# A change to a kernel

A Trainium2 kernel in Tile for eight cores. Each change is traced through the code before it is run; then its result is given, and at the end why.

## The inputs

From the reference program:

~~~python
D_MODEL = 1024
BATCH = 1
SEQ = 256
DEPTH = 2
GRID_W = 64
CTX_LEN = 256
N_HEADS = 16
QK_NOPE = 64
QK_ROPE = 32
ROPE_FREQS = QK_ROPE // 4
V_HEAD = 64
Q_LORA = 256
KV_LORA = 128
ROPE_THETA = 10000.0
ATTN_DIM = N_HEADS * V_HEAD
SM_SCALE = (QK_NOPE + QK_ROPE) ** -0.5
Q_BLOCK = 128
F_GROUPS = 4
F_GROUP_DIM = 128
FOURIER_DIM = F_GROUPS * F_GROUP_DIM
OFF_KV = Q_LORA
OFF_KR = OFF_KV + KV_LORA
OFF_F = OFF_KR + QK_ROPE
OFF_G = OFF_F + FOURIER_DIM
IN_COLS = OFF_G + 2 * D_MODEL
D_FF = 2816
N_EXPERTS = 8
TOP_K = 2
D_FF_EXPERT = 3584
N_DENSE = (DEPTH + 1) // 2
N_MOE = DEPTH // 2
ALPHA = (2 * DEPTH) ** 0.25
BETA = (8 * DEPTH) ** -0.25
LN_EPS = 1e-6
RMS_EPS = 1e-6
kernel_name = "hybrid_mla_fnet_moe_diffusion_block"
_drawn_inputs = setup_float32
def setup_float32(seed: int = 0) -> dict:
    key = jax.random.key(0)
    ks = jax.random.split(key, 32)
    def nrm(k, shape, scale):
        return jax.random.normal(k, shape, jnp.float32) * scale
    D = D_MODEL
    return {
        "x": nrm(ks[0], (BATCH, SEQ, D), 1.0),
        "c": nrm(ks[1], (BATCH, D), 1.0),
        "ctx": nrm(ks[2], (BATCH, CTX_LEN, D), 1.0),
        "c_ctx": nrm(ks[3], (D,), 1.0),
        "w_mod": nrm(ks[4], (DEPTH, D, 6 * D), 0.5 * D ** -0.5),
        "b_mod": nrm(ks[5], (DEPTH, 6 * D), 0.02),
        "w_in": nrm(ks[6], (DEPTH, D, IN_COLS), D ** -0.5),
        "g_q": 1.0 + nrm(ks[7], (DEPTH, Q_LORA), 0.02),
        "w_uq": nrm(ks[8], (DEPTH, Q_LORA, N_HEADS * (QK_NOPE + QK_ROPE)), Q_LORA ** -0.5),
        "g_kv": 1.0 + nrm(ks[9], (DEPTH, KV_LORA), 0.02),
        "w_uk": nrm(ks[10], (DEPTH, KV_LORA, N_HEADS * QK_NOPE), KV_LORA ** -0.5),
        "w_uv": nrm(ks[11], (DEPTH, KV_LORA, N_HEADS * V_HEAD), BETA * KV_LORA ** -0.5),
        "w_ao": nrm(ks[12], (DEPTH, ATTN_DIM, D), ATTN_DIM ** -0.5),
        "w_fo": nrm(ks[13], (DEPTH, FOURIER_DIM, D), BETA * FOURIER_DIM ** -0.5),
        "w_out": nrm(ks[14], (DEPTH, D, D), BETA * D ** -0.5),
        "ln1_g": 1.0 + nrm(ks[15], (DEPTH, D), 0.02),
        "ln1_b": nrm(ks[16], (DEPTH, D), 0.02),
        "ln2_g": 1.0 + nrm(ks[17], (DEPTH, D), 0.02),
        "ln2_b": nrm(ks[18], (DEPTH, D), 0.02),
        "w_ff_gate": nrm(ks[19], (N_DENSE, D, D_FF), D ** -0.5),
        "w_ff_up": nrm(ks[20], (N_DENSE, D, D_FF), BETA * D ** -0.5),
        "w_ff_down": nrm(ks[21], (N_DENSE, D_FF, D), BETA * D_FF ** -0.5),
        "w_router": nrm(ks[22], (N_MOE, D, N_EXPERTS), D ** -0.5),
        "b_router": nrm(ks[23], (N_MOE, N_EXPERTS), 0.01),
        "w_e_gate": nrm(ks[24], (N_MOE, N_EXPERTS, D, D_FF_EXPERT), D ** -0.5),
        "w_e_up": nrm(ks[25], (N_MOE, N_EXPERTS, D, D_FF_EXPERT), BETA * D ** -0.5),
        "w_e_down": nrm(ks[26], (N_MOE, N_EXPERTS, D_FF_EXPERT, D), BETA * D_FF_EXPERT ** -0.5),
    }
def setup_float32(seed=0):
    import zlib
    import numpy as np
    out = dict(_drawn_inputs(seed))
    spreads = {}
    factors = {'ctx': 8.0,
     'c_ctx': 8.0,
     'b_mod': 8.0,
     'g_q': 8.0,
     'w_uq': 8.0,
     'g_kv': 8.0,
     'w_uk': 8.0,
     'w_uv': 6.343,
     'w_ao': 6.248,
     'b_router': 57.254}
    for name, (base, spread) in spreads.items():
        noise = np.random.default_rng([zlib.crc32(name.encode()), seed]).standard_normal(out[name].shape)
        drawn = base * np.exp(spread * noise) if base else spread * noise
        out[name] = __import__('jax').numpy.asarray(drawn.astype(out[name].dtype))
    for name, factor in factors.items():
        out[name] = (out[name] * factor).astype(out[name].dtype)
    return out
def setup_inputs():
    return {k: jnp.asarray(v).astype(jnp.bfloat16) for k, v in setup_float32(0).items()}
~~~

## The kernel

This version passes the check below. Parts that the changes do not touch are left out, as marked.

~~~python
import ml_dtypes
import numpy as np
import concourse.bass as bass
from concourse import mybir
CORES = ("core_a", "core_b", "hbm")
BF = mybir.dt.bfloat16
F16 = mybir.dt.float16
F32 = mybir.dt.float32
ALU = mybir.AluOpType
ACTF = mybir.ActivationFunctionType
AX = mybir.AxisListType
D = 1024
ALPHA = 4 ** 0.25
SM = 96 ** -0.5
EPS = 1e-6
GROUPS = [list(range(8))]
NRING = 12
def input_shard_spec():
    return {
        "x": (None, CORES, None),
        "ctx": (None, CORES, None),
        "w_mod": (None, None, CORES),
        "w_uq": (None, None, CORES),
        "w_uk": (None, None, CORES),
        "w_uv": (None, None, CORES),
# ... lines 26 to 34 stand in the diff
    pos = np.stack([n // 64, n % 64], 1).astype(np.float64)
    inv = 1.0 / (10000.0 ** (np.arange(8) / 8.0))
    ang = pos[:, :, None] * inv
    cos, sin = np.cos(ang), np.sin(ang)
    tab = np.zeros((128, 8, 2, 32), np.float32)
    tab[0:64] = 1.0
    for a in range(2):
        for h in range(2):
            for f in range(8):
                for rep in (0, 32):
                    row = rep + a * 16 + h * 8 + f
                    tab[row, :, 0, :] = cos[:, a, f].reshape(8, 32)
                    tab[64 + row, :, 0, :] = (sin if h else -sin)[:, a, f].reshape(8, 32)
    return tab.reshape(128, 512)
def _dft_tables():
    n = np.arange(256)
    ang = 2 * np.pi * np.outer(n, n) / 256
    t = np.concatenate([np.cos(ang), np.sin(ang)], 1) / 16.0
    t = t.reshape(8, 32, 512).transpose(1, 0, 2)
    seq = np.concatenate([t, t], 0).astype(np.float16)
    d = np.arange(128)
    ang = 2 * np.pi * np.outer(d, d) / 128
    cd = np.stack([np.cos(ang), -np.sin(ang)], 0) / np.sqrt(128.0)
    cd = cd.reshape(2, 2, 64, 128).transpose(2, 1, 0, 3)
    return seq.reshape(64, 8 * 512), np.ascontiguousarray(cd).reshape(64, 512).astype(np.float16)
def kernel(tc, ins, outs):
    nc = tc.nc
    V, S, G, PE, SP = nc.vector, nc.scalar, nc.gpsimd, nc.tensor, nc.sync
    out = outs[0]
    rope_d = nc.inline_tensor(_rope_tables(), name="rope_tab")
# ... lines 65 to 74 stand in the diff
    kind_d = nc.inline_tensor(np.tile(np.kron(np.eye(2), np.ones((1, 32))), (2, 1)).astype(np.float16), name="kind_tab")
    id16_d = nc.inline_tensor(np.eye(128, dtype=np.float16), name="id16_tab")
    with tc.sbuf_pool(name="cst", bufs=1) as cp, tc.sbuf_pool(name="ring", bufs=NRING) as rp, \
            tc.sbuf_pool(name="wk", bufs=1) as wp, tc.psum_pool(name="ps", bufs=8) as pp, \
# ... lines 79 to 85 stand in the diff
        nbufs = {"p16": 3, "f2k": 6, "pT0": 2, "pT1": 2}
        def wt(shape, dt, name, bufs=1):
            tag = shared.get(name, name)
            return wp.tile(shape, dt, name=name, tag=tag, bufs=nbufs.get(tag, bufs))
        vra = cp.tile([96, 128], BF, name="vra")
        G.dma_start(out=vra[:], in_=ins["b_mod"].rearrange("l (k p) -> (l k) p", p=128))
        vrb = cp.tile([70, 128], BF, name="vrb")
        for j, nm in enumerate(["ln1_g", "ln1_b", "ln2_g", "ln2_b"]):
            G.dma_start(out=vrb[16 * j:16 * j + 16, :], in_=ins[nm].rearrange("l (k p) -> (l k) p", p=128))
        G.dma_start(out=vrb[64:68, :], in_=ins["g_q"].rearrange("l (k p) -> (l k) p", p=128))
# ... lines 96 to 103 stand in the diff
        id16 = cp.tile([128, 128], F16, name="id16")
        S.dma_start(out=id16[:], in_=id16_d[:, :])
        xin = wt([64, D], BF, "xin")
        S.dma_start(out=xin[0:32, :], in_=ins["x"][0])
        S.dma_start(out=xin[32:64, :], in_=ins["ctx"][0])
        wtan = cp.tile([1, 1], F32, name="wtan")
        V.memset(wtan[:], 0.0)
        S.activation(out=wtan[:], in_=wtan[:], func=ACTF.Tanh)
        idb = cp.tile([128, 128], BF, name="idb")
        pend, hold, depth = [], [], [4]
        def wdma(out, in_):
            d = SP.dma_start(out=out, in_=in_)
            if len(pend) >= depth[0]:
                tc.add_manual_dep(d.ins, pend[-depth[0]].ins.name,
                                  mybir.DependencyInfo(mybir.DependencyClass.Sync, mybir.DependencyReason.DATA), reason="depth")
            if hold:
                tc.add_manual_dep(d.ins, hold.pop().name, mybir.DependencyInfo(mybir.DependencyClass.Sync, mybir.DependencyReason.DATA), reason="hold")
            pend.append(d)
        def ring(name):
            return rp.tile([128, 4096], BF, tag="ring", name=name)
        class Halves:
            def __init__(self, name, src, ncol, k=8):
                self.t = []
                s_ = src.rearrange("(k p) c -> p k c", p=128)
                for i in range(0, k, 4):
                    t = ring(f"{name}{i}")[:, 0:4 * ncol].rearrange("p (k c) -> p k c", k=4)
                    for j in range(4):
                        wdma(out=t[:, j, :], in_=s_[:, i + j, :])
                    self.t.append(t)
# ... lines 133 to 135 left out
        mixc = wp.tile([128, 4096], BF, tag="mixc", name="mixc")
        rope = mixc[:, 0:1024].bitcast(F32)
        krw = mixc[:, 1024:2048].rearrange("p (k c) -> p k c", k=8)
        vpad = [[mixc[:, 2048 + 1024 * hl + 512 * h:2560 + 1024 * hl + 512 * h].bitcast(F16).rearrange("p (j d) -> p j d", j=4)
                 for h in range(2)] for hl in range(2)]
        tab = wp.tile([128, 4096], BF, tag="tab", name="tab")
# ... lines 142 to 148 left out
        def load_layer(l, w, part):
            win = ins["w_in"][l]
            if part == 1:
# ... lines 152 to 156 left out
                if l == 0:
                    wdma(out=seqt, in_=seq_d[:, :].rearrange("p (r n) -> p r n", r=8))
                w["fo"] = Halves(f"fo{l}", ins["w_fo"][l], 1024, k=4)
                return w
            if part == 2:
                w["ao"] = Halves(f"ao{l}", ins["w_ao"][l], 1024)
                w["out"] = Halves(f"ou{l}", ins["w_out"][l], 1024)
                return w
            w["a"] = Halves(f"wa{l}", win[:, 0:928], 928)
            uqr = wp.tile([128, 2, 192], BF, tag="uqr", name=f"uqr{l}")
            wdma(out=uqr[:], in_=ins["w_uq"][l].rearrange("(k p) c -> p k c", p=128))
            ukr = wp.tile([128, 2, 128], BF, tag="ukr", name=f"ukr{l}")
            wdma(out=ukr[:, 0, :], in_=ins["w_uk"][l])
            wdma(out=ukr[:, 1, :], in_=ins["w_uv"][l])
            w["uqr"], w["ukr"] = uqr, ukr
            return w
        class Pair:
            def __init__(self, name, srcs, n):
                self.t = []
                for i in range(2):
                    t = ring(f"{name}{i}")[:, 0:8 * n].rearrange("p (k g c) -> p k g c", k=4, g=2)
                    for j in range(0, 4, 2):
                        for g, s_ in enumerate(srcs):
                            wdma(out=t[:, j:j + 2, g, :], in_=s_.rearrange("(k p) c -> p k c", p=128)[:, 4 * i + j:4 * i + j + 2, :])
                    self.t.append(t)
            def __getitem__(self, key):
                _, k, g, c = key
                return self.t[k // 4][:, k % 4, g, c]
        wm = [load_mod(0), None]
        W0 = {}
        for part in range(3):
            load_layer(0, W0, part)
        wm[1] = load_mod(1)
        ffw = Pair("ffw", [ins["w_ff_gate"][0], ins["w_ff_up"][0]], 352)
# ... lines 191 to 199 stand in the diff
        br = cp.tile([32, 8], BF, name="br")
        SP.dma_start(out=br[:], in_=ins["b_router"][0:1, :].broadcast_to([32, 8]))
        picks = cp.tile([128, 256], F16, name="picks")
        SP.dma_start(out=picks[:], in_=pick_d[:, :])
        same = cp.tile([128, 128], F32, name="same")
        SP.dma_start(out=same[:], in_=same_d[:, :])
        oneb = cp.tile([128, 128], BF, name="oneb")
        V.memset(oneb[:], 1.0)
        ones = cp.tile([128, 3, 1], F32, name="ones")
        mhalf = cp.tile([128, 2], F32, name="mhalf")
        V.memset(mhalf[:], -0.5)
        ofull = cp.tile([128, 64], F32, name="ofull")
        V.memset(ofull[:], 1.0)
        onef = cp.tile([64, 128], F32, name="onef")
        V.memset(onef[:], 1.0)
        V.tensor_copy(out=idb[:], in_=id16[:])
        fw = cp.tile([64, 2, 96], F16, name="fw")
        V.memset(fw[:], 0.0)
        fm = cp.tile([64, 2], F32, name="fm")
# ... lines 219 to 221 left out
        pm = cp.tile([64, 2, 2, 4], F32, name="pm")
        V.memset(pm[:], 0.0)
        V.tensor_copy(out=pm[:, 1, :, 1], in_=fm[:])
        ftr = cp.tile([128, 2, 64], F16, name="ftr")
        V.memset(ftr[:], 0.0)
        SP.dma_start(out=ftr[96:100, 1, :], in_=kind_d[:, :])
        idf = cp.tile([128, 128], F32, name="idf")
        V.tensor_copy(out=idf[:], in_=id16[:])
# ... lines 230 to 237 left out
        p_ = pp.tile([128, 1024], BF, tag="b", name="ctp")
        PE.transpose(p_[:, 0:16], cr[:, :], idb[0:16, 0:16])
        ct = cp.tile([128, 2, 8], F32, name="ct")
        V.tensor_copy(out=ct[:], in_=p_[:, 0:16].rearrange("p (x k) -> p x k", x=2))
        cth = cp.tile([128, 2, 8], F32, name="cth")
        S.activation(out=cth[:], in_=ct[:], func=ACTF.Tanh, scale=0.5)
        V.scalar_tensor_tensor(out=ct[:], in0=cth[:], scalar=1.0, in1=ct[:], op0=ALU.add, op1=ALU.mult)
        V.tensor_scalar(out=ct[:], in0=ct[:], scalar1=0.5, scalar2=None, op0=ALU.mult)
        sc = cp.tile([128, 2, 2, 8], F16, name="sc")
        V.tensor_copy(out=sc[:, 0], in_=ct[:])
        V.tensor_tensor(out=sc[:, 1], in0=ct[:], in1=sc[:, 0], op=ALU.subtract)
        scv = sc[:].rearrange("p h x k -> p (h x) k")
        mod = [None, None]
        def do_mod(l):
# ... lines 252 to 257 left out
            own = wt([128, 6, 2], F32, f"modo{l}")
# ... lines 259 to 299 left out
        def lncst():
# ... lines 301 to 319 left out
            cs_ = cp.tile([128, 4, 8], F32, name="cs_")
            V.memset(cs_[:], 0.0)
            for i, (cz, cq, cm) in enumerate(lnc):
                V.tensor_reduce(out=cs_[:, i, 0:5], in_=cm[:].rearrange("p k c -> p c k"), axis=AX.X, op=ALU.add)
            lnc.append(cs_)
        def lnmean():
# ... lines 326 to 328 left out
            gm = cp.tile([64, 4, 8], F32, name="gm")
            V.tensor_copy(out=gm[:, :, 0:5], in_=p_[0:64, 0:32].rearrange("p (i c) -> p i c", i=4)[:, :, 0:5])
            lnc.append(gm)
        def stats(z, T, nz, nq, cz, cq, w0=0):
# ... lines 333 to 335 left out
            for h in range(2):
                z(h)
                S.activation(out=sq[:, 4 * h:4 * h + 4], in_=z.t[:, 4 * h:4 * h + 4], func=ACTF.Square)
# ... lines 339 to 341 left out
                    PE.matmul(p_[0:T, 0:nz], lhsT=z.t[:, k, :], rhs=cz(k), start=k == 0, stop=k == 7)
                for k in range(4 * h, 4 * h + 4):
                    PE.matmul(q_[0:T, 0:nq], lhsT=sq[:, k, :], rhs=cq(k), start=k == 0, stop=k == 7)
            st = wt([64, 8], F32, "lnst", bufs=2)
            V.tensor_copy(out=st[0:T, 0:nz], in_=p_[0:T, 0:nz])
            return st, q_
        def norm_z(z, bc, T, shift=ALU.subtract, E=V):
            xn = wt([128, 8, 64], F32, "xn", bufs=2)[:, :, 0:T]
            for h in range(2):
                ks = slice(4 * h, 4 * h + 4)
                E.tensor_tensor(out=xn[:, ks], in0=z[:, ks], in1=bc[:, 0, :].unsqueeze(1).broadcast_to([128, 4, T]), op=ALU.mult)
                E.tensor_tensor(out=xn[:, ks], in0=xn[:, ks], in1=bc[:, 1, :].unsqueeze(1).broadcast_to([128, 4, T]), op=shift)
            return xn
# ... lines 355 to 361 stand in the diff
            def __call__(self, h):
                pass
        def ln(z, T, nm):
            z = z if hasattr(z, "t") else Ready(z)
            one = lambda k: ones[:, 0, 0:1]
            st, q_ = stats(z, T, 1, 1, one, one)
            w = wt([64, 4], F32, "lnw", bufs=2)
            V.tensor_tensor(out=w[0:T, 0:1], in0=st[0:T, 0:1], in1=st[0:T, 0:1], op=ALU.mult)
            V.scalar_tensor_tensor(out=w[0:T, 0:1], in0=q_[0:T, 0:1], scalar=EPS, in1=w[0:T, 0:1], op0=ALU.add, op1=ALU.subtract)
            G.tensor_tensor(out=w[0:T, 1:2], in0=w[0:T, 0:1], in1=mhalf[0:T, 0:1], op=ALU.pow)
            V.tensor_tensor(out=w[0:T, 2:3], in0=st[0:T, 0:1], in1=w[0:T, 1:2], op=ALU.mult)
            return norm_z(z.t, bcast_rows([w[0:T, 1:2], w[0:T, 2:3]], T), T)
        def fold_vec(l, og, l2, csc, csh):
            fv = wt([128, 8, 128], F16, "fv")
            V.memset(fv[:], 0.0)
            fvv = fv[:, :, 0:96].rearrange("p k (c x j) -> p k c x j", c=3, j=4)[:, :, :, 0:2, :]
            vec = wt([128, 8, 2, 4], F32, "vec")
            for i in range(2):
                V.tensor_tensor(out=vec[:, :, :, i], in0=mod[l2][:, csc],
                                in1=vt[l][:, og + 8 * i:og + 8 * i + 8].unsqueeze(2).broadcast_to([128, 8, 2]), op=ALU.mult)
            V.tensor_copy(out=vec[:, :, :, 2], in_=mod[l2][:, csc])
            V.tensor_copy(out=vec[:, :, :, 3], in_=mod[l2][:, csh])
            for c in (0, 2):
                V.tensor_copy(out=fvv[:, :, c], in_=vec[:])
            V.tensor_tensor(out=fvv[:, :, 1], in0=vec[:], in1=fvv[:, :, 0], op=ALU.subtract)
            for c in range(2):
                V.tensor_copy(out=fv[:, :, 96 + 2 * c:98 + 2 * c], in_=fvv[:, :, c, :, 3])
            return fv
        def fold_rows(fv):
            rw = wt([128, 8, 128], F16, "rows")
            for h in range(2):
                p_ = ps("rw")
                for k in range(4):
                    PE.matmul(p_[:, 128 * k:128 * k + 128], lhsT=fv[:, 4 * h + k, :], rhs=id16[:], start=True, stop=True)
                S.copy(out=rw[:, 4 * h:4 * h + 4, :], in_=p_[:].rearrange("p (k c) -> p k c", k=4))
            return rw
        class LnPair:
            def __init__(self, z, nx, l, og, rw):
# ... lines 400 to 407 left out
                r, nm, nmu2 = c(1), c(2), c(8)
# ... lines 409 to 467 left out
        def affine(xn, l, og, T, nm, E=V):
# ... lines 469 to 492 left out
        def layer_mixer(l, X, modulated, W, hook=lambda n: None):
# ... lines 494 to 499 left out
            hT = wt([128, 8, 2, 64], F16, "hT")
# ... lines 501 to 531 left out
            else:
                prep_q(W)
                vec = fold_vec(0, 48, 0, 4, 3)
# ... lines 535 to 557 left out
            LAT = wt([128, 2, 4, 64], F16, "LAT")
            S.copy(out=LAT[:, 0], in_=L32[:])
            V.tensor_tensor(out=LAT[:, 1], in0=L32[:], in1=LAT[:, 0], op=ALU.subtract)
            LR = wt([128, 8, 2, 4, 64], F16, "LR")
            exchange(LR[:].rearrange("p r a m t -> p r (a m t)"), LAT[:].rearrange("p a m t -> p (a m t)"),
                     repeat="R p f -> S p R f")
            if l:
                vec = fold_vec(1, 48, 1, 4, 3)
            ulo = wt([64, 512], F32, "ulo")
            S.copy(out=ulo[:], in_=pu[64:128, :])
            U = wt([64, 512], F16, "U")
# ... lines 569 to 571 left out
            UR = wt([64, 8, 64], F16, "UR")
# ... lines 573 to 586 left out
            pkr, pk, pqr, pqn = ps("kr"), ps("k"), ps("qr"), ps("q")
# ... lines 588 to 613 left out
            ckv = wt([128, 2, 512], F16, "ckv")
# ... lines 615 to 638 left out
            def soft1(c_, h, qb):
# ... lines 640 to 643 left out
                p16 = wt([128, 512], F16, "p16", bufs=3)
# ... lines 645 to 647 left out
            def soft2(c_, h, qb):
                p16, sm = st_[c_, h, qb]
# ... lines 650 to 654 left out
            def transp(c_, h, qb):
                p16, dgr = st_[c_, h, qb]
# ... lines 657 to 675 left out
            def fourier():
# ... lines 677 to 686 left out
                abr = wt([64, 8, 2, 2, 32], F16, "abr")
# ... lines 688 to 690 left out
            def mix():
# ... lines 692 to 697 left out
                f16 = wt([128, 4, 64], F16, "f16")[:, :, 0:T]
# ... lines 699 to 708 left out
            for i in range(n + 4):
# ... lines 710 to 722 left out
                if i == (3 if last else 4):
                    abr = fourier()
# ... lines 725 to 738 left out
            m2 = wt([128, 8, 64], F32, "m2")[:, :, 0:T]
# ... lines 740 to 751 left out
            mT = wt([128, 8, 2, 64], F16, "mT")
            for h in range(2):
                ks = slice(4 * h, 4 * h + 4)
                V.scalar_tensor_tensor(out=m1[:, ks], in0=gates[0][:, ks], scalar=1.0, in1=v4h(pa[h]), op0=ALU.add, op1=ALU.mult)
                V.tensor_tensor(out=m1[:, ks], in0=m1[:, ks], in1=m2[:, ks], op=ALU.add)
                S.copy(out=mT[:, ks, 0, 0:T], in_=m1[:, ks])
                if not last:
                    V.tensor_tensor(out=mT[:, ks, 1, 0:T], in0=m1[:, ks], in1=mT[:, ks, 0, 0:T], op=ALU.subtract)
            py = [ps("y"), ps("y")]
            for mh, kh in ((0, 0), (1, 0), (0, 1), (1, 1)):
                for m in range(4):
                    for k in range(4 * kh, 4 * kh + 4):
                        for hl in range(nhl):
                            PE.matmul(py[mh][:, T * m:T * m + T], lhsT=W["out"][:, k, 512 * mh + 128 * m:512 * mh + 128 * m + 128],
                                      rhs=mT[:, k, hl, 0:T], start=kh == 0 and m == 0 and k == 0 and hl == 0,
                                      stop=kh == 1 and m == 3 and k == 7 and hl == nhl - 1)
            hook(3)
            return resid(l, 2, X[:, :, 0:T], lambda h: v4h(py[h]), nx), rw
        class resid:
            def __init__(self, l, cg, X, pyv, nx):
                self.a = l, cg, X, pyv, nx
                self.t = wt([128, 8, 64], F32, "z")[:, :, 0:32 * nx]
            def __call__(self, h):
                l, cg, X, pyv, nx = self.a
                ks = slice(4 * h, 4 * h + 4)
                z = self.t[:, ks]
# ... lines 778 to 786 stand in the diff
            for _ in range(n):
                e = order[len(ew)]
# ... lines 789 to 823 stand in the diff
        X = wt([128, 8, 64], F32, "X0")
        S.copy(out=X[:], in_=p_[:, 0:512].rearrange("p (k t) -> p k t", k=8))
        X = X[:]
        bn = wt([64, 2, 6], F32, "bn")
        for h in range(2):
            V.bn_stats(out=bn[:, h, :], in_=xin[:, 512 * h:512 * h + 512])
        w = wt([64, 4], F32, "lnw", bufs=2)
        V.bn_aggr(out=w[:, 0:2], in_=bn[:].rearrange("p h s -> p (h s)"))
        V.tensor_scalar(out=w[:, 1:2], in0=w[:, 1:2], scalar1=EPS, scalar2=None, op0=ALU.add)
        G.tensor_tensor(out=w[:, 2:3], in0=w[:, 1:2], in1=mhalf[0:64, 0:1], op=ALU.pow)
        vt = []
        p_ = pp.tile([128, 1024], BF, tag="b", name="vtp")
        PE.transpose(p_[:, 0:96], vra[:], idb[0:96, 0:96])
        PE.transpose(p_[:, 96:166], vrb[:], idb[0:70, 0:70])
        for l in range(2):
            t = cp.tile([128, 83], F32, name=f"vt{l}")
# ... lines 840 to 844 left out
            vt.append(t)
        V.tensor_tensor(out=w[:, 3:4], in0=w[:, 0:1], in1=w[:, 2:3], op=ALU.mult)
# ... lines 847 to 851 left out
        h16 = wt([128, 8, 64], F16, "h16")
        pair.modulated(lambda ks, h: S.copy(out=h16[:, ks], in_=h))
        hr = wt([128, 8, 8, 64], F16, "hr")
        exchange(hr[:].rearrange("p r k t -> p r (k t)"), h16[:].rearrange("p k t -> p (k t)"), repeat="R p f -> S p R f")
        finish_mod1 = do_mod(1)
        pair.x("X1")
        X1 = pair.x("X1")
# ... lines 859 to 861 left out
        for m in range(3):
# ... lines 863 to 871 left out
            th = wt([128, 512], F32, "th", bufs=2)
# ... lines 873 to 875 left out
            if m == 1:
                finish_mod1()
                vec = fold_vec(0, 64, 1, 1, 0)
        part = wt([128, 4, 8, 2, 64], F16, "part")
        prt = wt([128, 4, 8, 2, 64], F16, "prt")
        pf = [ps("fsum"), ps("fsum")]
        ffc = tc.collective(replica_groups=GROUPS, shared_outs=[prt[:, h] for h in range(4)], sems=4)
# ... lines 883 to 895 left out
        for h in range(4):
            cc.wait_inc(cc.sems[h], incs[h], acquire=[prt[:, h]])
# ... lines 898 to 914 left out
        vec = lambda ap: lambda j: ap[:, j:8:2].unsqueeze(1).broadcast_to([128, 32, 4])
# ... lines 916 to 920 left out
        hm = wt([128, 8, 2, 32], F16, "hm")
# ... lines 922 to 926 left out
        S.copy(out=bcs[:], in_=pair.bc)
        pair.bc = bcs[:]
        hb = wt([128, 8, 32], BF, "hb")
        V.tensor_copy(out=hb[:], in_=h2)
# ... lines 931 to 934 left out
        htok = wt([32, 1024], BF, "htok")
        V.tensor_copy(out=htok[:, 0:512], in_=pt[0:32, 0:512])
        S.copy(out=htok[:, 512:1024], in_=pt[0:32, 512:1024])
        hall = wt([128, 2, 1024], BF, "hall")
        call = wt([128, 2, 8], F32, "call")
# ... lines 940 to 943 left out
        with tc.collective(replica_groups=GROUPS, shared_outs=[hall[:], call[:]], sems=2) as cc:
            recv_h, recv_c = cc.sems
            inc_h = send_rows(cc, hall, htok, recv_h)
            pr = ps("rt")
            for k in range(8):
                for hl in range(2):
                    PE.matmul(pr[0:32, 0:8], lhsT=hm[:, k, hl, :], rhs=wr[:, k, :], start=k == 0 and hl == 0, stop=k == 7 and hl == 1)
            lg = wt([32, 8], F32, "lg")
            V.tensor_tensor(out=lg[:], in0=pr[0:32, 0:8], in1=br[:], op=ALU.add)
# ... lines 953 to 957 left out
            S.activation(out=el[:], in_=lg[:], func=ACTF.Exp, bias=nmx[:])
            V.scalar_tensor_tensor(out=el[:], in0=lg[:], scalar=top[:, 1:2], in1=el[:], op0=ALU.is_ge, op1=ALU.mult)
            es = wt([32, 1], F32, "es")
            V.tensor_reduce(out=es[:], in_=el[:], axis=AX.X, op=ALU.add)
            V.reciprocal(out=es[:], in_=es[:])
            V.tensor_scalar(out=el[:], in0=el[:], scalar1=es[:], scalar2=None, op0=ALU.mult)
            inc_c = send_rows(cc, call, el, recv_c)
            cc.wait_inc(recv_c, inc_c, acquire=[call[:]])
            cc.wait_inc(recv_h, inc_h, acquire=[hall[:]])
        X3 = pair.x("X3")
        xr = wt([128, 2, 32, 4], F32, "xr")
        S.activation(out=xr[:], in_=X3.rearrange("p (q j) t -> p j t q", j=2), func=ACTF.Copy, scale=ALPHA)
        for i, (bank, col) in enumerate(((0, 256), (1, 0), (1, 256))):
            rows(bank, col, lambda j: vr[i][:, j].rearrange("p t q -> p (t q)"))
        rows(0, 0, lambda j: xr[:, j].rearrange("p t q -> p (t q)"))
        warm(2)
        xg = wt([128, 2, 256], F32, "xg")
        gb = wt([128, 2, 256], F32, "gb")
        S.copy(out=xg[:], in_=pw[0][:].rearrange("p (c f) -> p c f", c=2))
        S.copy(out=gb[:], in_=pw[1][:].rearrange("p (c f) -> p c f", c=2))
# ... lines 978 to 995 stand in the diff
        Pm = {}
# ... lines 997 to 1017 stand in the diff
            for j in range(2):
                k = 2 * kk + j
# ... lines 1020 to 1047 stand in the diff
            while len(ew) < len(order):
                n = order[len(ew)]
                r = rings.index(n) if n in rings else 0
                if r >= NRING and rings[r - NRING] not in used:
                    return
                prefetch(1)
# ... lines 1054 to 1130 stand in the diff
            (recv,) = cc.sems
            inc = 0
            for b in range(2):
                for f in range(2):
                    (V.tensor_copy if f else S.copy)(out=part[:, b, 512 * f:512 * f + 512], in_=eg[2 * b + f][:])
                inc += cc.remote_dma_broadcast_einops(prt[:, b, :], part[:, b, :], remote_sem=recv,
                                                      rearrange="R (S i) f -> S (R i) f")
            cc.wait_inc(recv, inc, acquire=[prt])
        pf = ps("fsum")
        for b in range(2):
            for q in range(4):
                w0 = 67 - 64 * b - q
                PE.matmul(pf[:, 0:256], lhsT=picks[:, w0:w0 + 128], rhs=prt[:, b, 256 * q:256 * q + 256],
                          start=b == 0 and q == 0, stop=b == 1 and q == 3)
        oall = wt([128, 8, 256], BF, "oall")
        last = tc.collective(replica_groups=GROUPS, shared_outs=[oall[:]], sems=1)
# ... lines 1147 to 1149 left out
        V.tensor_tensor(out=z[:], in0=pf[:, 0:256], in1=xg[:, 1], op=ALU.mult)
        V.scalar_tensor_tensor(out=z[:], in0=z[:], scalar=1.0, in1=xg[:, 0], op0=ALU.mult, op1=ALU.add, accum_out=st[:, 0:1])
        sq = wt([128, 256], F32, "sq")
        S.activation(out=sq[:], in_=z[:], func=ACTF.Square, accum_out=st[:, 1:2])
# ... lines 1154 to 1156 left out
        V.tensor_copy(out=w[:, 0:2], in_=pz[:, 0:2])
        V.tensor_tensor(out=w[:, 2:3], in0=w[:, 0:1], in1=w[:, 0:1], op=ALU.mult)
        V.scalar_tensor_tensor(out=w[:, 2:3], in0=w[:, 1:2], scalar=EPS, in1=w[:, 2:3], op0=ALU.add, op1=ALU.subtract)
        G.tensor_tensor(out=w[:, 3:4], in0=w[:, 2:3], in1=mhalf[:, 0:1], op=ALU.pow)
        V.scalar_tensor_tensor(out=z[:], in0=z[:], scalar=w[:, 0:1], in1=gb[:, 0], op0=ALU.subtract, op1=ALU.mult)
        ot = wt([128, 256], BF, "ot")
        V.scalar_tensor_tensor(out=ot[:], in0=z[:], scalar=w[:, 3:4], in1=gb[:, 1], op0=ALU.mult, op1=ALU.add)
        inc = cc.remote_dma_broadcast_einops(oall[:], ot[:], remote_sem=cc.sems[0], repeat="R p f -> S p R f")
        cc.wait_inc(cc.sems[0], inc, acquire=[oall[:]])
# ... lines 1166 to 1169 left out
~~~

## The check

Each version is built for the chip and then run in the instruction-level simulator with its race detector on. The run must end, and the outputs must be finite and agree with the reference within bounds. A version can fail by a data race, a semaphore race, a deadlock, NaN or inf, wrong values, a read of memory that it has not written, or a refusal by the build. The simulator fills memory that was never written with NaN and refuses most reads of bytes that still belong to an earlier tile. Tile gives a tile its slot at its first write; tiles of one tag take their slots in the order in which the code first writes them, while other ready work may be reordered; a deadlock over slots is found when the kernel is built.

## Change 1, to the kernel above

~~~diff
--- before.py
+++ after.py
@@ -26,9 +26,9 @@
         "w_ff_gate": (None, None, CORES),
         "w_ff_up": (None, None, CORES),
         "w_ff_down": (None, CORES, None),
-        "w_e_gate": (None, "core_a", None, ("core_b", "hbm")),
-        "w_e_up": (None, "core_a", None, ("core_b", "hbm")),
-        "w_e_down": (None, "core_a", ("core_b", "hbm"), None),
+        "w_e_gate": (None, None, None, CORES),
+        "w_e_up": (None, None, None, CORES),
+        "w_e_down": (None, None, CORES, None),
     }
 def _rope_tables():
     n = np.arange(256)
@@ -65,10 +65,8 @@
     seq_np, cd_np = _dft_tables()
     seq_d = nc.inline_tensor(seq_np, name="seq_tab")
     cd_d = nc.inline_tensor(cd_np, name="cd_tab")
-    own = np.array([[1 - r // 4, r // 4] for r in range(8)], np.float32)
-    own_d = nc.inline_tensor(own, name="own_tab")
     tri_d = nc.inline_tensor(np.triu(np.ones((128, 128)), 1).astype(ml_dtypes.bfloat16), name="tri_tab")
-    iota_d = nc.inline_tensor(np.arange(256).reshape(1, 256).astype(ml_dtypes.bfloat16), name="iota_tab")
+    iota_d = nc.inline_tensor(np.arange(512).reshape(1, 512).astype(np.float16), name="iota_tab")
     u, p = np.arange(256)[None, :], np.arange(128)[:, None]
     pick_d = nc.inline_tensor((u == 4 * (p % 16) + 67).astype(np.float16), name="pick_tab")
     same_d = nc.inline_tensor(np.kron(np.eye(32), np.ones((4, 4))).astype(np.float32) / 1024, name="same_tab")
@@ -79,7 +77,7 @@
             tc.tile_pool(name="dr", bufs=1, space=bass.MemoryType.DRAM) as dp, tc.manual_schedule():
         def ps(name="ps"):
             return pp.tile([128, 512], F32, tag="b", name=name)
-        shared = {"hall": "hr", "Hs": "prt", "htok": "hT", "xin": "hT", "mT": "hT", "Pm0": "U", "Pm1": "UR", "Pc": "ckv", "Cm0": "abs", "Cm1": "abr", "Cm2": "ats0", "Cm3": "atr0", "yT0": "tg0", "yT1": "tg1", "yS00": "kT0", "yS01": "kT1", "yS10": "qT0", "yS11": "qT1", "yS20": "pT0", "yS21": "pT0", "yS30": "pT1", "yS31": "pT1", "m2": "qT0", "xb": "f16", "part": "hr", "both": "hr", "oall": "prt", "xg": "X0", "gb": "X1", "xr": "tg0", "vr0": "tg1", "vr1": "ckv", "vr2": "abs", "hm": "LAT", "act": "pT0", "LR": "prt", "ftr": "p16", "vec": "p16", "X2": "X0", "X3": "X1", "fv": "ckv", "xo": "X0",
+        shared = {"hall": "hr", "Hs": "prt", "htok": "hT", "xin": "hT", "mT": "hT", "Pm0": "U", "Pm1": "UR", "Pc": "ckv", "Cm0": "abs", "Cm1": "abr", "Cm2": "ats0", "Cm3": "atr0", "yP0": "kT0", "yP1": "kT1", "yP2": "qT0", "yP3": "qT1", "yP4": "pT0", "yP5": "pT0", "yP6": "pT1", "yP7": "pT1", "yS0": "tg0", "yS1": "tg1", "yS2": "f2k", "yS3": "f2k", "Pt": "h16", "m2": "qT0", "xb": "f16", "part": "hr", "both": "hr", "oall": "prt", "xg": "X0", "gb": "X1", "xr": "tg0", "vr0": "tg1", "vr1": "ckv", "vr2": "abs", "hm": "LAT", "act": "pT0", "LR": "prt", "ftr": "p16", "vec": "p16", "X2": "X0", "X3": "X1", "fv": "ckv", "xo": "X0",
                   "h16b": "h16", "acte": "pT0", "ats1": "ats0", "atr1": "atr0"}
         for n_ in ("L32", "lsq", "sq", "xn", "h32", "ulo", "krf", "z", "m1", "th", "p32", "rt0", "rt1", "ot"):
             shared[n_] = "f2k"
@@ -96,8 +94,8 @@
         G.dma_start(out=vrb[68:70, :], in_=ins["g_kv"][:, :])
         tri = cp.tile([128, 128], BF, name="tri")
         G.dma_start(out=tri[:], in_=tri_d[:, :])
-        iota = cp.tile([128, 256], BF, name="iota")
-        G.dma_start(out=iota[:], in_=iota_d[0:1, :].broadcast_to([128, 256]))
+        iota = cp.tile([128, 512], F16, name="iota")
+        G.dma_start(out=iota[:], in_=iota_d[0:1, :].broadcast_to([128, 512]))
         cr = cp.tile([16, 128], BF, name="cr")
         S.dma_start(out=cr[0:8, :], in_=ins["c"][0].rearrange("(k p) -> k p", p=128))
         S.dma_start(out=cr[8:16, :], in_=ins["c_ctx"].rearrange("(k p) -> k p", p=128))
@@ -191,9 +189,6 @@
         ffd = ring("ffd")[:, 0:3 * 1024].rearrange("p (k c) -> p k c", k=3)
         wdma(out=ffd[:, 0:2, :], in_=ins["w_ff_down"][0][0:256].rearrange("(k p) c -> p k c", p=128))
         wdma(out=ffd[0:96, 2, :], in_=ins["w_ff_down"][0][256:352])
-        pid = SP.partition_id()
-        sel = cp.tile([128, 2], F32, name="sel")
-        SP.dma_start(out=sel[:], in_=own_d[bass.ds(pid, 1), :].broadcast_to([128, 2]))
         W1 = {}
         wr = cp.tile([128, 8, 8], BF, name="wr")
         SP.dma_start(out=wr[:], in_=ins["w_router"][0].rearrange("(k p) e -> p k e", p=128))
@@ -355,7 +350,7 @@
         def warm(n):
             p_ = ps("warm")
             for _ in range(n):
-                PE.matmul(p_[:], lhsT=oneb[:], rhs=iota[:].unsqueeze(1).broadcast_to([128, 2, 256]), start=True, stop=True)
+                PE.matmul(p_[:], lhsT=oneb[:], rhs=iota[:, 0:256].unsqueeze(1).broadcast_to([128, 2, 256]), start=True, stop=True)
         class Ready:
             def __init__(self, t):
                 self.t = t
@@ -778,9 +773,8 @@
                 V.tensor_tensor(out=v4(z, nx), in0=v4(pyv(h), nx),
                                 in1=mod[l][:, cg, ks, 0:nx].unsqueeze(3).broadcast_to([128, 4, nx, 32]), op=ALU.mult)
                 V.scalar_tensor_tensor(out=z, in0=X[:, ks], scalar=ALPHA, in1=z, op0=ALU.mult, op1=ALU.add)
-        order = [(x, c) for x in range(4) for c in "ABCDE"]
-        order.insert(7, (0, "F"))
-        alias = {(0, "F"): "tab", (1, "C"): "mixc"}
+        order = [(x, c) for x in range(8) for c in "GUD"]
+        alias = {(2, "U"): "tab", (2, "D"): "mixc"}
         rings = [e for e in order if e not in alias]
         ew = {}
         def prefetch(n):
@@ -789,35 +783,16 @@
                 x, c = e
                 t = wp.tile([128, 4096], BF, tag=alias[e], name=f"e{c}") if e in alias else ring(f"e{x}{c}")
                 ew[e] = t
-                def gateup(t, c0, n_):
-                    t = t[:, 0:16 * n_].rearrange("p (k g c) -> p k g c", k=8, g=2)
-                    for h in range(2):
-                        for g, nm in enumerate(("w_e_gate", "w_e_up")):
-                            wdma(out=t[:, 4 * h:4 * h + 4, g, :],
-                                 in_=ins[nm][0, x].rearrange("(k p) c -> p k c", p=128)[:, 4 * h:4 * h + 4, c0:c0 + n_])
-                def down_(y, b, o):
-                    wdma(out=t[:, o:o + 1024], in_=ins["w_e_down"][0, y, 128 * b:128 * b + 128])
-                if c in "ABD":
-                    gateup(t, 256 * "ABD".index(c), 256)
-                elif c == "C":
-                    for b in range(4):
-                        down_(x, b, 1024 * b)
-                elif c == "E":
-                    gateup(t, 768, 128)
-                    for b in (4, 5):
-                        down_(x, b, 1024 * b - 2048)
-                else:
-                    for y in range(4):
-                        down_(y, 6, 1024 * y)
+                for h in range(4):
+                    if c == "D":
+                        wdma(out=t[0:112, 1024 * h:1024 * h + 1024], in_=ins["w_e_down"][0, x, 112 * h:112 * h + 112])
+                    else:
+                        wdma(out=t[:, 896 * h:896 * h + 896].rearrange("p (k c) -> p k c", k=2),
+                             in_=ins["w_e_gate" if c == "G" else "w_e_up"][0, x].rearrange("(k p) c -> p k c", p=128)[:, 2 * h:2 * h + 2, :])
         def w_gu(x, t, k, g):
-            if t == 6:
-                o = 256 * k + 128 * g
-                return ew[x, "E"][:, o:o + 128]
-            o = 512 * k + 256 * g + 128 * (t % 2)
-            return ew[x, "ABD"[t // 2]][:, o:o + 128]
+            return ew[x, "GU"[g]][:, 448 * k + 112 * t:448 * k + 112 * t + 112]
         def w_d(x, t, m):
-            e, o = ((x, "C"), 1024 * t) if t < 4 else ((x, "E"), 1024 * t - 2048) if t < 6 else ((0, "F"), 1024 * x)
-            return ew[e][:, o + 128 * m:o + 128 * m + 128]
+            return ew[x, "D"][0:112, 1024 * t + 128 * m:1024 * t + 128 * m + 128]
         p_ = pp.tile([128, 1024], BF, tag="b", name="xtp")
         for k in range(8):
             PE.transpose(p_[:, 64 * k:64 * k + 64], xin[:, 128 * k:128 * k + 128], idb[0:64, 0:64])
@@ -978,18 +953,16 @@
         yacc = [ps(f"y{i}") for i in range(4)]
         for i in range(4):
             S.activation(out=yacc[i][:], in_=xg[:].rearrange("p c f -> p (c f)"), func=ACTF.Copy, scale=0.0)
-        ce = wt([128, 2, 4], F32, "ce")
-        V.tensor_scalar(out=ce[:], in0=call[:, :, 4:8], scalar1=sel[:, 1:2], scalar2=None, op0=ALU.mult)
-        V.scalar_tensor_tensor(out=ce[:], in0=call[:, :, 0:4], scalar=sel[:, 0:1], in1=ce[:], op0=ALU.mult, op1=ALU.add)
-        mkb = wt([128, 8], BF, "mkb")
+        ce = call
+        mkb = wt([128, 16], BF, "mkb")
         V.tensor_scalar(out=mkb[:], in0=ce[:].rearrange("p b x -> p (b x)"), scalar1=0.0, scalar2=None, op0=ALU.is_gt)
-        mk = wt([128, 2, 4], F32, "mk")
+        mk = wt([128, 2, 8], F32, "mk")
         V.tensor_scalar(out=mk[:], in0=ce[:], scalar1=0.0, scalar2=None, op0=ALU.is_gt)
         pp_ = ps("pos")
-        PE.matmul(pp_[:, 8:16], lhsT=oneb[:], rhs=mkb[:], start=True, stop=True)
-        PE.matmul(pp_[:, 0:8], lhsT=tri[:], rhs=mkb[:], start=True, stop=True)
-        pos = wt([128, 4, 4], F32, "pos")
-        pc = V.tensor_copy(out=pos[:].rearrange("p j x -> p (j x)"), in_=pp_[:, 0:16])
+        PE.matmul(pp_[:, 16:32], lhsT=oneb[:], rhs=mkb[:], start=True, stop=True)
+        PE.matmul(pp_[:, 0:16], lhsT=tri[:], rhs=mkb[:], start=True, stop=True)
+        pos = wt([128, 4, 8], F32, "pos")
+        pc = V.tensor_copy(out=pos[:].rearrange("p j x -> p (j x)"), in_=pp_[:, 0:32])
         hold.append(pc.ins)
         prefetch(2)
         V.tensor_tensor(out=pos[:, 1, :], in0=pos[:, 1, :], in1=pos[:, 2, :], op=ALU.add)
@@ -997,21 +970,32 @@
         def pick(x):
             Pm[x] = wt([128, 2, 256], BF, f"Pm{x % 2}")
             for b in range(2):
-                (G if x else V).tensor_scalar(out=Pm[x][:, b, :], in0=iota[:], scalar1=pos[:, b, x:x + 1], scalar2=mk[:, b, x:x + 1],
+                (G if x else V).tensor_scalar(out=Pm[x][:, b, :], in0=iota[:, 0:256], scalar1=pos[:, b, x:x + 1], scalar2=mk[:, b, x:x + 1],
                                 op0=ALU.is_equal, op1=ALU.mult)
-        nf = wt([1, 2, 4], F32, "nf")
-        V.tensor_tensor(out=nf[:, 0, :], in0=pos[0:1, 2, :], in1=pos[0:1, 3, :], op=ALU.add)
         pick(0)
-        ni = wt([1, 2, 4], mybir.dt.int32, "ni")
-        V.tensor_scalar(out=ni[:, 0, :], in0=nf[:, 0, :], scalar1=64.0, scalar2=None, op0=ALU.max)
-        V.tensor_scalar(out=nf[:, 1, :], in0=nf[:, 0, :], scalar1=128.0, scalar2=None, op0=ALU.is_gt)
-        V.tensor_scalar(out=ni[:, 1, :], in0=nf[:, 1, :], scalar1=511.0, scalar2=1.0, op0=ALU.mult, op1=ALU.add)
-        shp = {}
+        cnt = wt([128, 8], F32, "cnt")
+        V.tensor_tensor(out=cnt[:], in0=pos[:, 2, :], in1=pos[:, 3, :], op=ALU.add)
+        ni = wt([1, 8], mybir.dt.int32, "ni")
+        V.tensor_scalar(out=ni[:], in0=cnt[0:1, :], scalar1=64.0, scalar2=None, op0=ALU.max)
+        pick(1)
+        off = wt([128, 8], F32, "off")
+        G.memset(off[:, 0:1], 0.0)
+        for x in range(7):
+            G.tensor_tensor(out=off[:, x + 1:x + 2], in0=off[:, x:x + 1], in1=cnt[:, x:x + 1], op=ALU.add)
+        oi = wt([1, 8], mybir.dt.int32, "oi")
+        G.tensor_scalar(out=oi[:], in0=off[0:1, :], scalar1=512.0, scalar2=None, op0=ALU.min)
+        pk = wt([128, 2, 8], F32, "pk")
+        for b in range(2):
+            G.tensor_tensor(out=pk[:, b, :], in0=pos[:, b, :], in1=off[:], op=ALU.add)
+        yP = [wt([128, 768], BF, f"yP{m}", bufs=1) for m in range(8)]
+        shp, offs = {}, {}
         def load_shapes(x):
-            for c in range(2):
-                reg = PE.value_load(ni[0:1, c, x:x + 1])
-                shp[x, c] = PE.shape_register(2 * x + c)
-                PE.move_shape([shp[x, c]], [[(1, reg)]])
+            reg = PE.value_load(ni[0:1, x:x + 1])
+            shp[x] = PE.shape_register(x)
+            PE.move_shape([shp[x]], [[(1, reg)]])
+        def load_offsets(x):
+            for E in (V, S):
+                offs[x, E is V] = E.value_load(oi[0:1, x:x + 1], min_val=0, max_val=512)
         eg = [ps(f"eg{i}") for i in range(4)]
         Hs = wt([128, 2, 8, 256], BF, "Hs")
         def gather(x, kk, ph):
@@ -1020,28 +1004,42 @@
                 for b in range(2):
                     o, r_ = ph[:, 256 * j:256 * j + 256], Pm[x][:, b, :]
                     if x:
-                        o, r_ = o.shape_from_register(shp[x, 0]), r_.shape_from_register(shp[x, 0])
+                        o, r_ = o.shape_from_register(shp[x]), r_.shape_from_register(shp[x])
                     PE.matmul(o, lhsT=hall[:, b, 128 * k:128 * k + 128], rhs=r_, start=b == 0, stop=b == 1)
             (V.tensor_copy if kk == 1 or (x == 0 and kk == 3) else S.copy)(out=Hs[:, x % 2, 2 * kk:2 * kk + 2, :], in_=ph[:].rearrange("p (j t) -> p j t", j=2))
         for kk in range(4):
             gather(0, kk, eg[kk])
         load_shapes(0)
-        Cm = {}
-        Pc = {}
-        def weights_by_token(x):
-            Pc[x] = wt([128, 2, 256], F16, "Pc")
+        for m in range(8):
+            (V if m % 2 else G).memset(yP[m][:], 0.0)
+        s8 = wt([128, 2, 8], F32, "s8")
+        sw = wt([128, 2, 2], F32, "sw")
+        def token_slots():
+            V.scalar_tensor_tensor(out=pk[:], in0=pk[:], scalar=1.0, in1=mk[:], op0=ALU.add, op1=ALU.mult)
+            pt_ = wt([128, 8], F32, "pkt")
             for b in range(2):
-                G.tensor_scalar(out=Pc[x][:, b, :], in0=iota[:], scalar1=pos[:, b, x:x + 1], scalar2=ce[:, b, x:x + 1],
-                                op0=ALU.is_equal, op1=ALU.mult)
-        def weights_by_slot(x, bank):
+                V.max(out=s8[:, b, :], in_=pk[:, b, :])
+                for j in range(2):
+                    V.scalar_tensor_tensor(out=pt_[:], in0=pk[:, b, :], scalar=s8[:, b, j:j + 1], in1=ce[:, b, :],
+                                           op0=ALU.is_equal, op1=ALU.mult, accum_out=sw[:, b, j:j + 1])
+            V.tensor_scalar(out=s8[:], in0=s8[:], scalar1=-1.0, scalar2=None, op0=ALU.add)
+        Pc = wt([128, 2, 512], F16, "Pc")
+        def weights_by_token(b, j):
+            o = wt([128, 512], F16, "Pt")[:] if j else Pc[:, b, :]
+            G.tensor_scalar(out=o, in0=iota[:], scalar1=s8[:, b, j:j + 1], scalar2=sw[:, b, j:j + 1],
+                            op0=ALU.is_equal, op1=ALU.mult)
+            if j:
+                G.tensor_tensor(out=Pc[:, b, :], in0=Pc[:, b, :], in1=o, op=ALU.add)
+        Cm = []
+        def weights_by_slot(bank):
             pct = bank.bitcast(F16)
-            for q in range(2):
+            for j in range(4):
                 for b in range(2):
-                    c0 = 256 * q + 128 * b
-                    PE.transpose(pct[:, c0:c0 + 128], Pc[x][:, b, 128 * q:128 * q + 128], id16[:])
-            Cm[x] = wt([128, 2, 256], BF, f"Cm{x}")
-            for q in range(2):
-                S.copy(out=Cm[x][:, q, :], in_=pct[:, 256 * q:256 * q + 256])
+                    c0 = 256 * j + 128 * b
+                    PE.transpose(pct[:, c0:c0 + 128], Pc[:, b, 128 * j:128 * j + 128], id16[:])
+            for j in range(4):
+                Cm.append(wt([128, 256], BF, f"Cm{j}"))
+                S.copy(out=Cm[j][:], in_=pct[:, 256 * j:256 * j + 256])
         acts, used, yS = {}, set(), {}
         def spent(*e):
             used.add(e)
@@ -1054,77 +1052,63 @@
         def hidden(x, t, p_):
             for g in range(2):
                 for k in range(8):
-                    PE.matmul(p_[:, 256 * g:256 * g + 256].shape_from_register(shp[x, 0]),
+                    PE.matmul(p_[0:112, 256 * g:256 * g + 256].shape_from_register(shp[x]),
                               lhsT=w_gu(x, t, k, g),
-                              rhs=Hs[:, x % 2, k, :].shape_from_register(shp[x, 0]), start=k == 0, stop=k == 7)
-            if t in (1, 3, 5):
-                spent(x, "ABD"[t // 2])
-            t1 = wt([128, 512], F32, "th", bufs=2)[:, 0:256]
-            S.activation(out=t1, in_=p_[:, 0:256], func=ACTF.Tanh, scale=0.5)
-            V.scalar_tensor_tensor(out=t1, in0=t1, scalar=1.0, in1=p_[:, 0:256], op0=ALU.add, op1=ALU.mult)
+                              rhs=Hs[:, x % 2, k, :].shape_from_register(shp[x]), start=k == 0, stop=k == 7)
+                if t == 3:
+                    spent(x, "GU"[g])
+            t1 = wt([128, 512], F32, "th", bufs=2)[0:112, 0:256]
+            S.activation(out=t1, in_=p_[0:112, 0:256], func=ACTF.Tanh, scale=0.5)
+            V.scalar_tensor_tensor(out=t1, in0=t1, scalar=1.0, in1=p_[0:112, 0:256], op0=ALU.add, op1=ALU.mult)
             a_ = wt([128, 256], BF, "ea", bufs=4)
-            V.tensor_tensor(out=a_[:], in0=t1, in1=p_[:, 256:512], op=ALU.mult)
+            V.tensor_tensor(out=a_[0:112, :], in0=t1, in1=p_[0:112, 256:512], op=ALU.mult)
             acts[x, t] = a_
-        yT = {}
         def down(x, t):
             for m in range(8):
-                PE.matmul(yacc[m // 2][:, 256 * (m % 2):256 * (m % 2) + 256].shape_from_register(shp[x, 0]),
-                          lhsT=w_d(x, t, m), rhs=acts[x, t][:].shape_from_register(shp[x, 0]),
-                          start=t == 0 and m % 2 == 0, stop=t == 6 and m % 2 == 1)
-            if t in (3, 5):
-                spent(x, "C" if t == 3 else "E")
-            if t == 6:
-                for i in range(4):
-                    if i % 2 == 0:
-                        yT[x, i // 2] = wt([128, 4, 256], BF, f"yT{i // 2}")
-                    (V.tensor_copy if i % 2 else S.copy)(out=yT[x, i // 2][:, 2 * (i % 2):2 * (i % 2) + 2, :],
-                                                         in_=yacc[i][:].rearrange("p (j t) -> p j t", j=2))
-        def by_slot(x, q, bank):
-            py = bank.bitcast(BF)
+                PE.matmul(yacc[m // 2][:, 256 * (m % 2):256 * (m % 2) + 256].shape_from_register(shp[x]),
+                          lhsT=w_d(x, t, m), rhs=acts[x, t][0:112, :].shape_from_register(shp[x]),
+                          start=t == 0 and m % 2 == 0, stop=t == 3 and m % 2 == 1)
+            if t == 3:
+                spent(x, "D")
+                for m in range(8):
+                    (V.tensor_copy if m % 2 else S.copy)(out=yP[m][:, bass.ds(offs[x, m % 2 == 1], 256)],
+                                                         in_=yacc[m // 2][:, 256 * (m % 2):256 * (m % 2) + 256])
+        downs = {0: [(-1, 2)], 1: [(-1, 3)], 2: [], 3: [(0, 0), (0, 1)]}
+        for i in range(34):
+            x, t = i // 4, i % 4
+            if x < 8:
+                hidden(x, t, eg[i % 4])
+            for dx, dt_ in downs[t]:
+                if 0 <= x + dx < 8:
+                    down(x + dx, dt_)
+            if x < 8:
+                if t == 0:
+                    if x < 6:
+                        pick(x + 2)
+                    if x < 7:
+                        load_shapes(x + 1)
+                    else:
+                        weights_by_slot(eg[(i + 2) % 4])
+                if t == 1 and 2 <= x < 6:
+                    weights_by_token(x // 2 - 1, x % 2)
+                if x < 7:
+                    gather(x + 1, t, eg[(i + 2) % 4])
+                if t == 3:
+                    load_offsets(x)
+                    if x == 1:
+                        token_slots()
+        for j in range(4):
+            py = yacc[j].bitcast(BF)
+            yS[j] = wt([128, 1024], BF, f"yS{j}")
             for m in range(8):
-                PE.transpose(py[:, 128 * m:128 * m + 128], yT[x, m // 4][:, m % 4, 128 * q:128 * q + 128], idb[:])
-            yS[x, q] = wt([128, 1024], BF, f"yS{x}{q}")
-            (V.tensor_copy if q else S.copy)(out=yS[x, q][:], in_=py)
-        def scatter(b, xs):
-            for f in range(2):
-                for x in xs:
-                    for q in range(2):
-                        o, r_ = eg[2 * b + f][:], yS[x, q][:, 512 * f:512 * f + 512]
-                        if q:
-                            o, r_ = o.shape_from_register(shp[x, 1]), r_.shape_from_register(shp[x, 1])
-                        PE.matmul(o, lhsT=Cm[x][:, q, 128 * b:128 * b + 128], rhs=r_,
-                                  start=x == 0 and q == 0, stop=x == 3 and q == 1)
-        items = [(x, t) for x in range(4) for t in range(7)]
-        for i in range(30):
-            if i < 28:
-                x, t = items[i]
-                hidden(x, t, eg[i % 4 if x < 3 else 2 + i % 2])
-            if i >= 2:
-                down(*items[i - 2])
-            if i < 28:
-                more, bank = x < 3, eg[(i + 2) % 4]
-                if t == 0 and more:
-                    pick(x + 1)
-                if t == 0 and x == 0:
-                    weights_by_token(x)
-                if t == 1 and more:
-                    load_shapes(x + 1)
-                if t in (1, 2, 3, 4) and more:
-                    gather(x + 1, t - 1, bank)
-                if t == 5 and more:
-                    weights_by_slot(x, bank)
-                    weights_by_token(x + 1)
-                if t == 0 and not more:
-                    weights_by_slot(x, eg[1])
-                if t in (2, 3) and x:
-                    by_slot(x - 1, t - 2, eg[(i + 3) % 4 if more else t - 2])
-                if t in (4, 5, 6) and not more:
-                    scatter(0, (t - 4,))
-        scatter(1, (0, 1, 2))
-        for q in range(2):
-            by_slot(3, q, yacc[q])
-        for b in range(2):
-            scatter(b, (3,))
+                PE.transpose(py[:, 128 * m:128 * m + 128], yP[m][:, 128 * j:128 * j + 128], idb[:])
+            S.copy(out=yS[j][:, 0:512], in_=py[:, 0:512])
+            V.tensor_copy(out=yS[j][:, 512:1024], in_=py[:, 512:1024])
+        for j in range(4):
+            for b in range(2):
+                for f in range(2):
+                    PE.matmul(eg[2 * b + f][:], lhsT=Cm[j][:, 128 * b:128 * b + 128], rhs=yS[j][:, 512 * f:512 * f + 512],
+                              start=j == 0, stop=j == 3)
         both = wt([128, 2, 2, 1024], F16, "both")
         part, prt = both[:, 0], both[:, 1]
         with tc.collective(replica_groups=GROUPS, shared_outs=[prt], sems=1) as cc:
~~~

### Trace

1. Hunks in order.
 - Shard spec: the three expert weights are split over all eight cores on the hidden dimension.
 - Tables: `own_d` is gone, and `iota_d` becomes 512 fp16 values.
 - `shared`: `yP0..7` go to kT0, kT1, qT0, qT1, pT0 twice and pT1 twice; `yS0..3` to tg0, tg1 and f2k twice; `Pt` to h16.
 - `sel` is removed, and `warm` slices iota.
 - `order`, `alias`, `prefetch`, `w_gu` and `w_d` are rewritten.
 - Routing: `mkb` 16 wide, `pos` [128,4,8], new `cnt`, `off`, `oi`, `pk`, `yP`.
 - Slots: `token_slots`, `Pc` [128,2,512], `Cm[j]`.
 - Loop: 34 trips, 112-row hidden tiles, `yP` stores at a register offset, one final scatter.

2. Weight shapes. 3584/8 = 448 = 4×112. G and U tiles: trip h writes columns 896h..896h+895 as k=2h,2h+1 of 448 each, so k=7 ends at 3584, within 4096. `w_gu` reads 448k+112t; t=3, k=7 ends at 3584. D: row block h is written to `t[0:112, 1024*h:...]`, and `w_d` reads `[0:112, 1024*t+128*m...]`. Partitions 112..127 stay unwritten; does anything read them? The lhsT is `[0:112]` and the rhs is `acts[x, t][0:112, :]`, so no.

3. Prefetch and ring. The order has 24 entries, with aliases at indices 7 and 8. The old list, after `insert(7, ...)`, also had its aliases at 7 and 8, so unseen earlier prefetch calls meet tab and mixc at the same counts. There are 22 ring entries. Entry 12 (4D) needs 0G, marked at i=3; 5D (15) needs 1G at i=7; 6D (18) needs 2G at i=11; 7G (19) needs 3G at i=15; 7D (21) needs 3D at i=17. Uses are later: x=7 starts at i=28. Before the first `spent`, only (0,G) and (0,U) are needed, and the printed `prefetch(2)` guarantees two entries. (0,D) is first read by `down(0,0)` at i=3, after `hidden(0,3)` has called `spent`. Consumption follows ring order, so no slot waits on a later load.

4. Routing arithmetic. `pp_` columns 0:16 get the strict prefix counts and 16:32 the totals. Both matmuls start the same bank; the second clears written bits but not data, as the Trainium skill's PSUM page states, and neither accumulates. The copy to `pos` gives rows 0,1 = prefix and 2,3 = totals, and row 1 then gains row 2. `cnt` is the sum of rows 2 and 3. `off[:,0]` is set to zero, and trips x=0..6 write columns 1..7, so `oi` and `pk` read only written columns. All operands on G are SBUF.

5. Can an expert overwrite another's valid columns? Expert x stores 256 columns from off[x]; its valid part is off[x]..off[x]+cnt[x]-1. Later experts begin at or after off[x+1]. That needs program order per `yP[m]`: every odd m is stored by V and every even m by S, each at its own engine's `offs` value, and the tile dependency orders them too. The largest offset is 512, and 512+256 = 768 equals the width. Memsets fill the tile first. With two picks per token the total is 512, so slots 0..511 are all valid.

6. Stale tails. Columns past max(cnt,64): `yacc` starts as xg scaled by 0; each `eg` bank is filled by `gather(0, kk, eg[kk])` at full width, since x=0 takes no register shape. Tails are therefore finite, and `hidden` reads only rows 0:112. Are `yacc` bits right? At t=0, even m starts and clears the bank; odd m then finds clear bits and overwrites; t=1..3 add. The next expert starts at its t=3, after `down(x-1,3)` at its t=1 copied the banks out.

7. Loop by hand. i=0: hidden(0,0) in eg0, pick(2), load_shapes(1), gather(1,0) in eg2. Pm0 is free, as gather(0) was emitted before the loop. i=3: hidden(0,3) in eg3, down(0,0), down(0,1), gather(1,3) in eg1, load_offsets(0). i=4: hidden(1,0) takes the fifth `ea`, that of act(0,0), already consumed at i=3. i=5: down(0,3), using offs[0]. i=18 (x=4,t=2): hidden in eg2, gather(5,2) in eg0. i=28: transposes into eg2, whose earlier use was hidden at i=26; hidden(7,2) takes eg2 at i=30. i=32, 33: down(7,2) and down(7,3); offs[7] was loaded at i=31. Every act(x,t) is read once, with `ea` of four slots sufficient: act(x,2) is read at x+1,t=0 and act(x,3) at x+1,t=1, before their slots are asked for at t=2 and t=3.

8. Combine weights. `token_slots` at i=7 makes pk = (slot+1)·mask; the 8-wide max puts the two slots in columns 0 and 1. Could equality match two experts? Slots of two experts are disjoint, so one match gives `sw`. If a second weight underflowed to 0, the match value 0 picks weights of 0 and slot -1 matches no iota. `weights_by_token` runs (0,0),(0,1),(1,0),(1,1) at x=2..5; the j=0 call writes `Pc` before the j=1 add. iota to 511 is exact in fp16. The transposes fill 8×128 = 1024 fp16 columns, one bank, before `Cm[j]`.

9. Final reduction. `yS[j]` is slots by 1024, written half by S and half by V from one bank; Tile serialises same-bank accesses by two engines. The four `eg` groups sit in separate banks, started at j=0 and stopped at j=3. The sum over eight cores now adds eight hidden slices of every expert, the same total as before, so the doubling left in the activation remains as it was.

10. Tags and operands. yP is 1536 B where yS00 was 2048 B; pT0 and pT1 have two slots each, so all eight yP live at once. Pt is 1024 B, equal to h16; Pc is 2048 B, equal to ckv; yS is 2048 B, as yT in tg0 and tg1 was. Growth is about 512 B for iota plus several tiny tiles; the total cannot be formed. PSUM: four yacc, pos, then four eg; pos is released by `pc` before the last eg is written. `warm` mixes bf16 with fp16; `W["out"]` with `mT` is the same bf16/fp16 pair in printed code. The offset store is bf16 into SBUF, where 2-byte alignment is enough by the Trainium skill's SBUF page. Shape registers run 0..7, the same numbers as the old 2x+c. `sel` and `pid` have no printed reader left; unseen lines cannot be checked.

11. Forecast. No fault was found. The riskiest new access is the 256-wide store at `bass.ds(offs[...], 256)`, closed by `yP` being 768 wide and `oi` capped at 512, with the tile dependency keeping the overwrite order. What remains is builder handling of register offsets on V and S. The change should pass.

Verdict before the run: it passes the check (chance of passing: 80 in 100).

### Result

The version was refused by the build.

~~~text
AssertionError: this matmul with shape_from_register operands is refused. Verified on hardware, with 128 partitions in rhs and in out at tile_position (0, 0): bf16 without a perf_mode; fp8 DoubleRow / DoubleRowSwInterleave without is_transpose. Got perf_mode=None, rhs dtype bfloat16, 128 partitions in rhs and 112 in out at (0, 0), is_transpose=false on TRN2
~~~

## Trying a fix

The message refuses a matmul with register-shaped operands whose rhs has 128 partitions and whose out has 112. That is `hidden`: `Hs` supplies 128 rows, while `p_[0:112, ...]` and the 112 columns of `w_gu` give 112. The change introduced 4 tiles of 112 for the 448 hidden columns of one core. `down` has the same slip mirrored: its rhs is `acts[x, t][0:112, :]`, its out 128. A repair that keeps the `shape_from_register` operands has to give both products 128 partitions, all finite, and count each hidden column once. Tiles starting at 0, 128, 256 and 320 cover 448 with real weights only, since 320+128=448; columns 320..383 occur twice. Zeroing rows 0..63 of the last activation removes the repeat. Padding 112 to 128 would instead read unwritten ring rows and, at k=7, columns beyond 3584.

~~~diff
--- before.py
+++ after.py
@@ -786,12 +786,14 @@
                 for h in range(4):
                     if c == "D":
-                        wdma(out=t[0:112, 1024 * h:1024 * h + 1024], in_=ins["w_e_down"][0, x, 112 * h:112 * h + 112])
+                        r0 = min(128 * h, 320)
+                        wdma(out=t[:, 1024 * h:1024 * h + 1024], in_=ins["w_e_down"][0, x, r0:r0 + 128])
                     else:
                         wdma(out=t[:, 896 * h:896 * h + 896].rearrange("p (k c) -> p k c", k=2),
                              in_=ins["w_e_gate" if c == "G" else "w_e_up"][0, x].rearrange("(k p) c -> p k c", p=128)[:, 2 * h:2 * h + 2, :])
         def w_gu(x, t, k, g):
-            return ew[x, "GU"[g]][:, 448 * k + 112 * t:448 * k + 112 * t + 112]
+            o = 448 * k + min(128 * t, 320)
+            return ew[x, "GU"[g]][:, o:o + 128]
         def w_d(x, t, m):
-            return ew[x, "D"][0:112, 1024 * t + 128 * m:1024 * t + 128 * m + 128]
+            return ew[x, "D"][:, 1024 * t + 128 * m:1024 * t + 128 * m + 128]
         p_ = pp.tile([128, 1024], BF, tag="b", name="xtp")
         for k in range(8):
@@ -1053,19 +1055,21 @@
             for g in range(2):
                 for k in range(8):
-                    PE.matmul(p_[0:112, 256 * g:256 * g + 256].shape_from_register(shp[x]),
+                    PE.matmul(p_[:, 256 * g:256 * g + 256].shape_from_register(shp[x]),
                               lhsT=w_gu(x, t, k, g),
                               rhs=Hs[:, x % 2, k, :].shape_from_register(shp[x]), start=k == 0, stop=k == 7)
                 if t == 3:
                     spent(x, "GU"[g])
-            t1 = wt([128, 512], F32, "th", bufs=2)[0:112, 0:256]
-            S.activation(out=t1, in_=p_[0:112, 0:256], func=ACTF.Tanh, scale=0.5)
-            V.scalar_tensor_tensor(out=t1, in0=t1, scalar=1.0, in1=p_[0:112, 0:256], op0=ALU.add, op1=ALU.mult)
+            t1 = wt([128, 512], F32, "th", bufs=2)[:, 0:256]
+            S.activation(out=t1, in_=p_[:, 0:256], func=ACTF.Tanh, scale=0.5)
+            V.scalar_tensor_tensor(out=t1, in0=t1, scalar=1.0, in1=p_[:, 0:256], op0=ALU.add, op1=ALU.mult)
             a_ = wt([128, 256], BF, "ea", bufs=4)
-            V.tensor_tensor(out=a_[0:112, :], in0=t1, in1=p_[0:112, 256:512], op=ALU.mult)
+            V.tensor_tensor(out=a_[:], in0=t1, in1=p_[:, 256:512], op=ALU.mult)
+            if t == 3:
+                V.memset(a_[0:64, :], 0.0)
             acts[x, t] = a_
         def down(x, t):
             for m in range(8):
                 PE.matmul(yacc[m // 2][:, 256 * (m % 2):256 * (m % 2) + 256].shape_from_register(shp[x]),
-                          lhsT=w_d(x, t, m), rhs=acts[x, t][0:112, :].shape_from_register(shp[x]),
+                          lhsT=w_d(x, t, m), rhs=acts[x, t][:].shape_from_register(shp[x]),
                           start=t == 0 and m % 2 == 0, stop=t == 3 and m % 2 == 1)
             if t == 3:
~~~

Every register-shaped matmul now has 128 partitions in rhs and out. Gate, up and down use the same starts 0, 128, 256, 320, and the memset leaves each of the 448 hidden columns counted once. Ring tiles stay within 4096 columns, and no tag grows. All rows read are written. The remaining risk is a fault the refusal hid, such as register offsets on V and S, `V.max`, or total SBUF space. Chance of passing: 70 in 100.

The patched version passed the check.

The run confirms that 128 partitions in rhs and out satisfy the build, and that the overlapped fourth tile with its zeroed rows gives right values in the simulator; the patched version was not run on a chip. The patch cures the fault for the check. It keeps the eight-way split and gives up only tiles without overlap: each expert repeats 64 hidden columns and gains one `V.memset`. The memset was not tested alone.

## Why change 1 failed

The deciding rule is the build's own, stated in its message: for bf16 without a perf_mode, register-shaped operands are accepted only with 128 partitions in both rhs and out at tile_position (0, 0).

Before the change every hidden tile was 128 wide, such as `ew[x, "E"][:, o:o + 128]`, and that kept both products within the rule. The refusal names only the `hidden` form; the mirrored form in `down` was mended in the same patch and never built alone.

On a chip. The build refuses this version, so no program exists and nothing reaches a chip.

The trace in hindsight. Step 2 fell short. What it states is true, but it saw the 112-row tiles and asked only whether partitions 112 to 127 are read. Step 10, on tags and operands, checked the shape registers only for their numbers, "the same numbers as the old 2x+c".

It was assumed that `shape_from_register` accepts any partition count. The diff shows the contrast: the removed lines had `p_[:, 256 * g:256 * g + 256].shape_from_register(shp[x, 0])` and `acts[x, t][:].shape_from_register(shp[x, 0])`, all 128 partitions. The added lines are the first printed ones to give a register-shaped operand fewer. That novelty deserved a question, though the limit itself is a builder rule.

Step 11 is wrong where it forecasts that the change should pass. It placed the remaining risk in register offsets on V and S, which is not what the build refused; the patched version keeps them and passed. The other counts hold on recount: 22 ring entries, the bank rotation, and 512+256 = 768.

To carry over. When a change retiles a matmul whose operands use `shape_from_register`, check the partition counts of both rhs and out: for bf16 without a perf_mode, this builder lists as verified only 128 in each at tile_position (0, 0).
